# A change to a kernel

A Trainium2 kernel in raw Bass. Each change is traced through the code before it is run; then its result is given, and at the end why.

## The inputs

From the reference program:

~~~python
D_MODEL = 1024
BATCH = 1
SEQ = 2048
DEPTH = 1
GDN_HEAD_DIM = 128
GDN_WIDTH = D_MODEL // 2
GDN_HEADS = GDN_WIDTH // GDN_HEAD_DIM
GDN_CONV = 4
CHUNK = 64
SC_WIDTH = D_MODEL - GDN_WIDTH
SC_GROUPS = 8
SC_CONV = 3
MIX_WIDTH = GDN_WIDTH + SC_WIDTH
IN_COLS = 4 * GDN_WIDTH + 2 * GDN_HEADS + 3 * SC_WIDTH
N_MEM = 256
XATTN_HEADS = 4
XATTN_HEAD_DIM = D_MODEL // XATTN_HEADS
D_FF = ((8 * D_MODEL + 3 * 256 - 1) // (3 * 256)) * 256
EPS = 1e-6
kernel_name = "hybrid_gdn_shortconv_memxattn_block"
_drawn_inputs = setup_inputs
def setup_inputs(seed: int = 0) -> dict:
    key = jax.random.key(seed)
    ks = jax.random.split(key, 24)
    f32 = jnp.float32
    L = DEPTH
    def dense(k, fan_in, shape):
        return jax.random.normal(k, shape, f32) * (fan_in ** -0.5)
    def gain(k, n):
        return 1.0 + 0.02 * jax.random.normal(k, (L, n), f32)
    dt = jnp.exp(jax.random.uniform(ks[5], (L, GDN_HEADS), f32, np.log(1e-3), np.log(1e-1)))
    return {
        "x": jax.random.normal(ks[0], (BATCH, SEQ, D_MODEL), f32),
        "mem": jax.random.normal(ks[1], (BATCH, N_MEM, D_MODEL), f32),
        "norm_mix_g": gain(ks[2], D_MODEL),
        "w_in": dense(ks[3], D_MODEL, (L, D_MODEL, IN_COLS)),
        "conv_qkv_w": dense(ks[4], GDN_CONV, (L, GDN_CONV, 3 * GDN_WIDTH)),
        "a_log": jnp.log(jax.random.uniform(ks[6], (L, GDN_HEADS), f32, 1.0, 16.0)),
        "dt_bias": dt + jnp.log(-jnp.expm1(-dt)),
        "gdn_norm_g": gain(ks[7], GDN_HEAD_DIM),
        "conv_sc_w": dense(ks[8], SC_CONV, (L, SC_CONV, SC_WIDTH)),
        "sc_norm_g": gain(ks[9], SC_WIDTH),
        "w_out": dense(ks[10], MIX_WIDTH, (L, MIX_WIDTH, D_MODEL)),
        "norm_x_g": gain(ks[11], D_MODEL),
        "norm_mem_g": gain(ks[12], D_MODEL),
        "w_xq": dense(ks[13], D_MODEL, (L, D_MODEL, D_MODEL)),
        "w_xk": dense(ks[14], D_MODEL, (L, D_MODEL, D_MODEL)),
        "w_xv": dense(ks[15], D_MODEL, (L, D_MODEL, D_MODEL)),
        "w_xo": dense(ks[16], D_MODEL, (L, D_MODEL, D_MODEL)),
        "norm_ffn_g": gain(ks[17], D_MODEL),
        "w_gate": dense(ks[18], D_MODEL, (L, D_MODEL, D_FF)),
        "w_up": dense(ks[19], D_MODEL, (L, D_MODEL, D_FF)),
        "w_down": dense(ks[20], D_FF, (L, D_FF, D_MODEL)),
        "norm_final_g": 1.0 + 0.02 * jax.random.normal(ks[21], (D_MODEL,), f32),
    }
def setup_inputs(seed=0):
    import zlib
    import numpy as np
    out = dict(_drawn_inputs(seed))
    spreads = {}
    factors = {'gdn_norm_g': 7.845,
     'sc_norm_g': 4.825,
     'norm_x_g': 8.0,
     'norm_mem_g': 8.0,
     'norm_ffn_g': 4.748,
     'norm_final_g': 2.747}
    for name, (base, spread) in spreads.items():
        noise = np.random.default_rng([zlib.crc32(name.encode()), seed]).standard_normal(out[name].shape)
        drawn = base * np.exp(spread * noise) if base else spread * noise
        out[name] = __import__('jax').numpy.asarray(drawn.astype(out[name].dtype))
    for name, factor in factors.items():
        out[name] = (out[name] * factor).astype(out[name].dtype)
    return out
~~~

## The kernel

This version passes the check below. Parts that the changes do not touch are left out, as marked.

~~~python
import concourse.bass as bass
from concourse import mybir
from contextlib import ExitStack
f32 = mybir.dt.float32
f32r = mybir.dt.float32r
ACT = mybir.ActivationFunctionType
ALU = mybir.AluOpType
AX = mybir.AxisListType
P = 128
SEQ = 2048
D = 1024
KT = D // P
# ... lines 13 to 17 left out
NH = 4
HD = 128
# ... lines 20 to 23 left out
FF = 2816
NPAIR = FF // (2 * P)
EPS = 1e-6
LEVELS = 7
# ... lines 28 to 78 left out
STEPS = ["load", "start", "gram", "a1t"] + [f"{x}{l}" for l in range(1, LEVELS) for x in "yx"] + list("wvo")
# ... lines 80 to 84 left out
def block_kernel(nc, x, mem, w_units, w_ab, conv_w, sc_w, a_log, dt_bias, gdn_g, sc_g,
                 g_mix, g_mem, g_x, g_ffn, g_fin, out):
    ctx = ExitStack()
    with ctx:
        cursor = [16512]
        def sb(name, shape, dt=f32, at=None):
            size = 4
            for s in shape[1:]:
                size *= s
            size = (size + 31) // 32 * 32
            if at is None:
                at = cursor[0]
                cursor[0] += size
            else:
                at, at_list = at[0], at
                at_list[0] += size
            assert at + size <= 229344, (name, at + size)
            return nc.alloc_sbuf_tensor_at(name, shape, dt, offset=at)
# ... lines 103 to 111 left out
        even_mask = sb("even_mask", [P, LEVELS - 1, P // 2])
# ... lines 113 to 124 left out
        state = sb("state", [P, NH, HD])
        gate_ab = sb("gate_ab", [P, TT, 8])
        G = {k: sb("gate_" + k, [P, TT, NH]) for k in
             ("t0", "t1", "t2", "t3", "t4", "g", "gc", "beta", "nbeg", "fdec", "elast", "egc")}
# ... lines 129 to 177 left out
        sc_y = sb("sc_y", [P, 2, CH], at=z)
        qk = sb("qk", [P, 2, 2, NH, P], at=z)
        vv = sb("vv", [P, 2, NH, P], at=z)
        kqn = sb("kqn", [P, NH, 2, P], at=z)
        ge = sb("ge", [P, 2, NH, P], at=z)
        diff = sb("diff", [P, NH, P], at=z)
        gcb = sb("gcb", [P, NH, P], at=z)
# ... lines 185 to 197 stand in the diff
        gc_rows = sb("gc_rows", [TT * NH, P], at=[z[0]])
        oo = sb("oo", [P, NH, P], at=z)
        zz = sb("zz", [P, 2, NH, P], at=z)
        rn = sb("rn", [P, 2, NH, P], at=z)
        sq_hi = sb("sq_hi", [P, 2, NH, P], f32r, at=[slot3_lo])
        sq_lo = sb("sq_lo", [P, 2, NH, P], f32r, at=z)
# ... lines 204 to 259 left out
        S = {}
        def sems(names):
            for n in names.split():
                S[n] = sem(n)
        sems("const_in const_made wab_hi_ready wab_lo_ready gain_in")
        sems("raw_ready0 raw_ready1 raw_ready2 prep_raw2 prep_raw3 w_hi_ready w_lo_ready")
        sems("ss_ready ln_ready y_ready nstat xn_ready tr_full0 tr_full1 tr_hi tr_lo0 tr_lo1 "
             "out_stored")
        sems("vm_full pr_full pr_hi pr_lo pr_stored0 pr_stored1 pr_stored2 pr_stored3")
        sems("ab_full0 ab_full1 ab_out abt_full gate_step_dve gate_step_act gate_gc_full")
        for b in range(4):
# ... lines 271 to 281 stand in the diff
        sems("row_full0 row_full1 row_out0 row_out1 h_in0 h_in1 h_in2 h_in3 mix_in0 mix_in1 "
             "mix_hi_ready mix_lo_ready")
        sems("s_full mx_step mx_ready p_exp rs_ready p_ready pt_full pt_hi pt_lo")
        sems("prod_full combined copied silu_ready joined a_made a_stored0 a_stored1")
        def bank(b, n=1):
            return PS[:, b:b + n, :] if n > 1 else PS[:, b, :]
        def flat(ap):
# ... lines 289 to 293 left out
        def r4(ap):
            return ap.rearrange("p (h t) -> p h t", h=NH)
# ... lines 296 to 396 left out
        def gate(name, m):
            return over_tokens(G[name][:, bass.ds(m, 1), :].rearrange("p n h -> p (n h)"))
# ... lines 399 to 415 left out
        def hflat(t):
            return t.rearrange("p h t -> p (h t)")
        def squares_lo(pool, n, hi):
            pool.wait_ge(S["sqh_ready"], n + 1)
            pool.wait_ge(S["nrm_full"], n)
            for a in range(2):
                for hh in range(0, NH, 2):
                    last = pool.tensor_tensor(hflat(sq_lo[:, a, hh:hh + 2, :]),
                                              hflat(rn[:, a, hh:hh + 2, :]),
                                              hflat(hi[:, a, hh:hh + 2, :]).bitcast(f32),
                                              ALU.subtract)
            last.then_inc(S["sql_ready"], 1)
        def decays_pool(pool, n, m, par):
            pool.wait_ge(S["dec_ready"], n + 1)
            pool.tensor_tensor(dec[par][:, 0, :, :], dec[par][:, 0, :, :], gate("beta", m),
                               ALU.mult).then_inc(S["decm_ready"], 1)
            pool.wait_ge(S["decm_ready"], n * 3 + 1)
            pool.wait_ge(S["a1t_full"], n)
            pool.tensor_tensor(am0[:, :, :], dec[par][:, 0, :, :], over_heads(first_mask[:, :]),
                               ALU.mult).then_inc(S["decm_ready"], 1)
            pool.tensor_tensor(dec[par][:, 1, :, :], dec[par][:, 1, :, :], over_heads(upto[:, :]),
                               ALU.mult).then_inc(S["decm_ready"], 1)
        def chunk_pool(pool, half, m, par, j, last, split_lo):
            n = half * TT + m
            n_u = unit(half, U_MIX + j * 3)
            def blocks(l):
                if l == 1:
                    pool.wait_ge(S["a_ready"], n + 1)
                    pool.wait_ge(S["y_full"], n * 6)
                elif l == 2:
                    pool.wait_ge(S["a1t_full"], n + 1)
                else:
                    pool.wait_ge(S["y_full"], n * 6 + l - 2)
# ... lines 449 to 451 left out
                pool.tensor_tensor(am[:, l % 2, :, :].rearrange("p h (m c) -> p h m c", c=c),
                                   even[:, :, :, 0, :],
                                   mask.unsqueeze(1).broadcast_to([P, NH, P // (2 * c), c]),
                                   ALU.mult).then_inc(S["am_ready"], 1)
            for step in STEPS:
# ... lines 457 to 467 left out
                if step == "x6" and not last:
# ... lines 469 to 480 left out
        def gates_act(act, half):
# ... lines 482 to 485 left out
            act.activation(G["t1"][:, :, :], G["t1"][:, :, :], ACT.Exp).then_inc(own, 1)
            act.wait_ge(dve, d + GD["bmin"])
            act.activation(G["beta"][:, :, :], G["beta"][:, :, :], ACT.Exp).then_inc(own, 1)
            act.wait_ge(dve, d + GD["w1"])
            act.activation(G["t3"][:, :, :], G["t2"][:, :, :], ACT.Ln).then_inc(own, 1)
        def gates_act_late(act, half):
# ... lines 492 to 494 left out
            act.activation(G["egc"][:, :, :], G["gc"][:, :, :], ACT.Exp).then_inc(own, 1)
            act.activation(G["elast"][:, :, :], G["t0"][:, :, :], ACT.Exp).then_inc(own, 1)
            act.activation(G["fdec"][:, :, :], G["t1"][:, :, :], ACT.Exp).then_inc(own, 1)
# ... lines 498 to 505 left out
        def store_stage(act, half, j, u, c):
            act.dma_start(qkvz_d[u, bass.ds(j, 1), :, bass.ds(half * HALF + c * CH, CH)]
# ... lines 508 to 519 left out
        def load_qk(act, half, m, par):
            cols = bass.ds(half * HALF + m * P, P)
# ... lines 522 to 525 left out
        def load_v(act, half, m, par):
            cols = bass.ds(half * HALF + m * P, P)
            act.dma_start(vv[:, par, :, :], qkvz_d[2, :, :, cols].rearrange("h p t -> p h t"))\
                .then_inc(S[f"ld{par}"], 16)
        def store_gc(act, half):
            act.wait_ge(S["gate_gc_full"], half * 2 + 2)
            act.activation(gc_rows[:, :], PS[0:TT * NH, 4, 0:P], ACT.Copy)\
                .then_inc(S["gct_ready"], 1)
            act.wait_ge(S["gct_ready"], half + 1)
            act.dma_start(gc_d[bass.ds(half * TT, TT), :].rearrange("m (h t) -> (m h) t", h=NH),
                          gc_rows[:, :]).then_inc(S["gc_stored"], 16)
        def load_gc(act, half, m):
            act.dma_start(gcb[:, :, :].rearrange("p h t -> p (h t)"),
                          gc_d[bass.ds(half * TT + m, 1), :].broadcast_to([P, NH * P]))\
                .then_inc(S["ldg"], 16)
        def load_z(act, half, m, par):
            act.dma_start(zz[:, par, :, :], qkvz_d[3, :, :, bass.ds(half * HALF + m * P, P)]
# ... lines 543 to 553 left out
        def load_third(act, half):
            act.dma_start(mix_third[:, :], mix_d[NH + 2, :, bass.ds(half * HALF, HALF)])\
                .then_inc(S["mix_in0"], 16)
        def load_mix(act, half, kk):
            act.dma_start((mix_first if kk < 2 else mixraw)[:, kk % 2, :],
                          mix_d[(kk + KT // 2) % KT, :, bass.ds(half * HALF, HALF)])\
# ... lines 560 to 564 left out
        def squares(act, half, m, par, first=False):
            n = half * TT + m
            act.wait_ge(S[f"ld{par}"], (n - par) * 24 + (32 if first else 48))
            act.wait_ge(S["kqn_ready"], n * 2)
# ... lines 569 to 571 left out
            act.wait_ge(S["nrm_full"], n)
            act.activation(pair((sq_first if first else sq_hi)[:, :, :, :]), pair(rn[:, :, :, :]),
                           ACT.Copy)\
                .then_inc(S["sqh_ready"], 1)
        def exp_gc(act, half, m, par, first):
            n = half * TT + m
            if first:
                act.wait_ge(S["gc_full"], half + 1)
# ... lines 580 to 583 left out
            act.activation(hflat(ge[:, par, :, :]),
                           bank(7) if first else hflat(gcb[:, :, :]), ACT.Exp)\
                .then_inc(S["egb_ready"], 1)
        def relus(act, n, par, finished):
            act.wait_ge(S["diff_ready"], n + 1)
            act.wait_ge(S["am_ready"], finished * 6)
            act.wait_ge(S["o_full"], finished)
            for i, sign in enumerate((1.0, -1.0)):
                act.activation(hflat(dec[par][:, i, :, :]), hflat(diff[:, :, :]), ACT.Relu,
                               scale=sign).then_inc(S["relu_ready"], 1)
        def exp_decays(act, n, par):
            act.wait_ge(S["relu_ready"], n * 2 + 2)
            act.activation(pair(dec[par][:, :, :, :]), pair(dec[par][:, :, :, :]), ACT.Exp,
                           scale=-1.0).then_inc(S["dec_ready"], 1)
        def ln_norms(act, n, b=6):
            act.wait_ge(S["nrm_full"], n + 1)
# ... lines 600 to 612 left out
        def store_o(act, half, m):
            act.wait_ge(S["oo_ready"], half * TT + m + 1)
            act.dma_start(mix_d[0:NH, :, bass.ds(half * HALF + m * P, P)]
# ... lines 616 to 626 left out
        def store_sc(act, half, j, c):
            act.wait_ge(S["scyn_ready"], (half * 4 + j) * 2 + c + 1)
            act.dma_start(mix_d[bass.ds(j + 4, 1), :, bass.ds(half * HALF + c * CH, CH)]
# ... lines 630 to 641 left out
        def chunk_act(act, half, m, par, j, first, last, split_hi):
            n = half * TT + m
            R = half * 4 + j
            for step in STEPS:
                l = int(step[1]) if step[0] in "yx" else 0
                if step == "gram":
# ... lines 648 to 651 left out
                    if not last:
                        act.wait_ge(S["vt_full"], n)
# ... lines 654 to 659 left out
                if step[0] == "y":
                    act.wait_ge(S["y_full"], n * 6 + l)
                    act.wait_ge(S["xy_full"], n * 6 + l - 1)
                    for e in range(2):
                        half_p = slice(e * 64, e * 64 + 64)
                        act.activation(Ym[half_p, :, half_p],
                                       bank(3)[half_p, 0:2 * P].rearrange("p (q c) -> p q c", q=2)
                                       [:, :, half_p], ACT.Copy).then_inc(S["ym_ready"], 1)
                    act.wait_ge(S["xt_full"], n * 6 + l)
                    act.activation(hflat(Tm[:, :, :]), bank(2 if l == 1 else 5)[:, 0:2 * P],
                                   ACT.Copy).then_inc(S["t_ready"], 1)
                if step == "y6" and not last:
                    ln_norms(act, n + 1)
                if par == 0 and step == "y2":
                    act.wait_ge(S["sc_full0"], R * 3 + 1)
                    act.wait_ge(S["sc_halo_out"], R)
                    act.activation(sc_u[:, 2:2 + CH], bank(0), ACT.Copy).then_inc(S["c_out"], 1)
                if par == 0 and step == "y6":
                    act.wait_ge(S["sc_full1"], R * 3 + 1)
                    act.activation(sc_u[:, 2 + CH:2 + 2 * CH], bank(1), ACT.Copy)\
# ... lines 680 to 705 left out
                    if not last:
                        load_z(act, half, m + 1, 1 - par)
                if step == "y5" and not last:
                    exp_gc(act, half, m + 1, 1 - par, False)
                if step == "x5" and not last:
                    relus(act, n + 1, 1 - par, n)
# ... lines 712 to 720 stand in the diff
                        act.wait_ge(S["sc_full1"], (R + 1) * 3)
                        mix_hi(act, half, 0)
                        act.wait_ge(S["y_stored"], (half * 8 + 6) * 16)
                        load_third(act, half)
                if step == "v":
                    act.wait_ge(S["vn_full"], n + 1)
                    act.wait_ge(S["kv_full"], n)
                    act.activation(hflat(vnew[:, :, :]), bank(3), ACT.Copy)\
                        .then_inc(S["vnew_ready"], 1)
                    if par == 1:
                        sc_squares(act, R, 0)
                if step == "o":
                    act.wait_ge(S["o_full"], n + 1)
                    act.wait_ge(S["ont_full"], n)
                    act.activation(hflat(osq[:, :, :]), bank(4), ACT.Square)\
# ... lines 736 to 745 left out
        def mix_hi(act, half, i):
            for k in range(2):
# ... lines 748 to 751 left out
                act.activation(mix_rows(i)[0][:, k, :], mix_source(i, k), ACT.Copy)\
                    .then_inc(S["mix_hi_ready"], 1)
        def prep_hi(act, item):
            act.wait_ge(S["pr_full"], PREP[item] + 1)
            src, hi, lo = prep_halves(item)
            if item[0] == "p":
                i = int(item[1:])
                act.wait_ge(S[f"pr_stored{i % 4}"], i // 4 * 16)
                act.activation(hi[:, 0:CH], src[:, 0:CH], ACT.Copy).then_inc(S["pr_hi"], 1)
            else:
                act.activation(hi, src, ACT.Copy).then_inc(S["pr_hi"], 1)
# ... lines 763 to 776 left out
        def att_pt_hi(act, half, hp, t):
# ... lines 778 to 784 left out
            act.activation(flat(pt_hi[:, t % 3, :, :]), bank(2 + t % 2), ACT.Copy)\
# ... lines 786 to 833 left out
        def group_hi(act, half, g):
            act.wait_ge(S[f"tr_full{g % 2}"], group_count(half, g) + 1)
            act.activation(group_halves(g)[0], group_out(g), ACT.Copy).then_inc(S["tr_hi"], 1)
        def part_hi(act, half, j, s, k, first=False):
# ... lines 838 to 846 left out
            act.activation(part[k][0][:, :], part_source(s, k), ACT.Copy)\
                .then_inc(S["w_hi_ready"], 1)
        def first_down_hi(act, half, k):
            if k == 1:
                act.wait_ge(S["raw_ready0"], down_loads(half, 0) - 32)
                act.wait_ge(S["prod_full"], prods(half, NPAIR - 1, 1, 0))
                for i in range(2):
                    act.activation(down[0][0][i][:, :], gu_raw[0][i][:, :], ACT.Copy)\
                        .then_inc(S["w_hi_ready"], 1)
            if k == 3:
                act.wait_ge(S["raw_ready0"], down_loads(half, 0))
                act.wait_ge(S["prod_full"], prods(half, NPAIR - 1, 1, 1))
                for i in range(2):
                    act.activation(mid[0][0][i][:, :], mid_raw[0][i][:, :], ACT.Copy)\
                        .then_inc(S["w_hi_ready"], 1)
        def down_hi(act, half, q):
# ... lines 863 to 865 left out
            for i in range(4):
                dst = (down_rows if i < 2 else mid_rows)(q)[0]
                act.activation(dst[i % 2][:, :], down_source(q, i)[:, :], ACT.Copy)\
                    .then_inc(S["w_hi_ready"], 1)
        def gate_up_act(act, half, j, s, following):
# ... lines 871 to 874 left out
            for k in range(SPLITS):
                if k == 1:
                    act.wait_ge(S["prod_full"], prods(half, j, s, 1))
                    act.wait_ge(S[f"a_stored{s}"], 32 * (half * NPAIR + j))
                    act.activation(copied[s][0][:, :], bank(1), ACT.Copy).then_inc(S["copied"], 1)
# ... lines 880 to 884 left out
        def gates_dve(dve, half, late):
# ... lines 886 to 897 left out
            g = {k: v[:, :, :] for k, v in G.items()}
# ... lines 899 to 904 left out
            if late == 2:
                step("nb", lambda: dve.tensor_tensor(g["nbeg"], g["beta"], g["egc"], ALU.mult), 6)
                step("nn", lambda: dve.tensor_scalar(g["nbeg"], g["nbeg"], -1.0, None, ALU.mult))
# ... lines 908 to 917 left out
            step("a", lambda: dve.tensor_tensor(g["t0"], a_in, tile_bias, ALU.add))
# ... lines 919 to 921 left out
            step("w1", lambda: dve.tensor_scalar(g["t2"], g["t1"], 1.0, None, ALU.add), 1)
            step("wm", lambda: dve.tensor_scalar(g["t4"], g["t2"], -1.0, None, ALU.add))
# ... lines 924 to 927 left out
            step("l2", lambda: dve.tensor_tensor(g["t3"], g["t3"], g["g"], ALU.add))
            step("l3", lambda: dve.tensor_tensor(g["t3"], g["t3"], g["t1"], ALU.mult))
            step("sp", lambda: dve.scalar_tensor_tensor(flat(g["t3"]), flat(g["t0"]), 0.0,
                                                        flat(g["t3"]), ALU.max, ALU.add))
            step("g", lambda: dve.tensor_tensor(g["g"], g["t3"], tile_nega, ALU.mult))
            step("b1", lambda: dve.tensor_scalar(g["beta"], g["beta"], 1.0, None, ALU.add), 2)
            step("b2", lambda: dve.reciprocal(g["beta"], g["beta"]))
        def conv_dve(dve, R, j, u, c, g, ci):
# ... lines 936 to 941 left out
            def tap(i):
                return cw[:, bass.ds(j, 1), u, i:i + 1].rearrange("p n k -> p (n k)")
            dve.tensor_scalar(acc, ci[:, c * CH:c * CH + CH], tap(0), None, ALU.mult)\
                .then_inc(S["conv_step"], 1)
            for i in (1, 2):
                dve.wait_ge(S["conv_step"], k + i)
                dve.scalar_tensor_tensor(acc, ci[:, c * CH + i:c * CH + i + CH], tap(i), acc,
                                         ALU.mult, ALU.add).then_inc(S["conv_step"], 1)
            dve.wait_ge(S["conv_step"], k + 3)
            dve.scalar_tensor_tensor(acc, ci[:, c * CH + 3:c * CH + 3 + CH], tap(3), acc,
                                     ALU.mult, ALU.add).then_inc(S["conv_ready"], 1)
        def triangle_g(dve, m, par, finished):
            dve.wait_ge(S["o_full"], finished)
            dve.tensor_tensor(ge[:, par, :, :], over_heads(upto[:, :]), gate("g", m), ALU.mult)\
                .then_inc(S["gu_ready"], 1)
        def differences(dve, half, m, par, first):
            n = half * TT + m
            if first:
                dve.wait_ge(S["gc_full"], half + 1)
            else:
                dve.wait_ge(S["ldg"], gc_loads(half, m))
            dve.wait_ge(S["relu_ready"], n * 2)
            dve.tensor_tensor(diff[:, :, :], r4(bank(7)) if first else gcb[:, :, :],
                              gate("gc", m), ALU.subtract)\
# ... lines 966 to 972 stand in the diff
                                     rn[:, 0, :, :], ALU.mult, ALU.mult)\
                .then_inc(S["kqn_ready"], 1)
            dve.wait_ge(S["egb_ready"], n + 1)
            dve.wait_ge(S["kqn_ready"], n * 2 + 2)
            dve.tensor_tensor(ge[:, par, :, :], ge[:, par, :, :], kqn[:, :, 1, :], ALU.mult)\
                .then_inc(S["qdec_ready"], 1)
# ... lines 979 to 981 left out
        def output_scale(dve, n):
# ... lines 983 to 990 left out
            dve.tensor_scalar(ost["w"][:, :], ost["v"][:, :], -0.5, 1.5, ALU.mult, ALU.add)\
# ... lines 992 to 995 left out
        def outputs_scaled(dve, n):
            dve.wait_ge(S["ostep"], n * 4 + 4)
            dve.tensor_tensor(on[:, :, :], r4(bank(4)), over_tokens(ost["r"][:, :]), ALU.mult)\
                .then_inc(S["on_ready"], 1)
        def output_o(dve, n, m, par):
# ... lines 1001 to 1003 left out
            dve.scalar_tensor_tensor(hflat(oo[:, :, :]), bank(7), gdng[:, 0:1],
                                     hflat(zz[:, par, :, :]), ALU.mult, ALU.mult)\
                .then_inc(S["oo_ready"], 1)
        def even_columns(dve, n, l):
            dve.wait_ge(S["x_ready"], n * LEVELS + l)
            dve.wait_ge(S["xt_full"], n * 6 + l - 1)
            dve.tensor_copy(Xe[:, :, :].rearrange("p q (m c) -> p (q m) c", c=1 << l),
                            even_blocks(Xm[:, :, :], l)).then_inc(S["xe_ready"], 1)
        def sc_tap(dve, R, j, c, i):
            w = scw[:, bass.ds(j, 1), i:i + 1].rearrange("p n k -> p (n k)")
# ... lines 1014 to 1020 left out
            else:
                dve.wait_ge(S[f"sc_step{c}"], R * 3 + i)
                dve.scalar_tensor_tensor(sc_acc[:, c, :], src, w, sc_acc[:, c, :], ALU.mult, ALU.add)\
# ... lines 1024 to 1035 left out
        def sc_normalise(dve, R, j, c):
            dve.wait_ge(S["scr_ready"], R * 2 + c + 1)
            dve.wait_ge(S[f"scy_ready{c}"], R + 1)
            dve.scalar_tensor_tensor(
                sc_y[:, c, :], sc_y[:, c, :], scg[:, bass.ds(j, 1), :].rearrange("p n k -> p (n k)"),
# ... lines 1041 to 1047 left out
        def chunk_dve(dve, half, m, par, j, first, last):
# ... lines 1049 to 1053 left out
            for step in STEPS:
                l = int(step[1]) if step[0] in "yx" else 0
                if step == "gram":
                    if not first:
                        output_scale(dve, n - 1)
                    dve.wait_ge(S["gram_full"], n + 1)
                    dve.wait_ge(S["decm_ready"], n * 3 + 3)
                    dve.tensor_tensor(two(am0[:, :, :]), gram[:, :, :, 0, :], two(am0[:, :, :]),
                                      ALU.mult).then_inc(S["am0_ready"], 1)
                    dve.tensor_tensor(two(A[:, 0, :, :]), gram[:, :, :, 0, :], two(A[:, 0, :, :]),
                                      ALU.mult).then_inc(S["a_ready"], 1)
                if step == "a1t":
# ... lines 1066 to 1068 left out
                    dve.wait_ge(S["vt_full"], n + 1)
                    dve.wait_ge(S["vn_full"], n)
                    dve.tensor_tensor(vb[:, :, :], r4(bank(3)), gate("beta", m), ALU.mult)\
                        .then_inc(S["vb_ready"], 1)
                    dve.wait_ge(S["a1t_full"], n + 1)
                    dve.tensor_tensor(Xm[:, :, :], over_heads(ident[:, :]), r4(bank(2)),
                                      ALU.subtract).then_inc(S["x_ready"], 1)
# ... lines 1076 to 1082 left out
                if step == "y1":
                    dve.tensor_tensor(two(A[:, 1, :, :]), gram[:, :, :, 1, :], two(A[:, 1, :, :]),
                                      ALU.mult).then_inc(S["attn_ready"], 1)
                if step[0] == "x":
                    dve.wait_ge(S["xy_full"], n * 6 + l)
                    dve.wait_ge(S["x_ready"], n * LEVELS + l)
                    dve.tensor_tensor(
                        odd_blocks(Xm[:, :, :], l), odd_blocks(Xm[:, :, :], l),
                        bank(4)[:, 0:NH * P // 2].rearrange("p (m c) -> p m c", c=1 << l),
# ... lines 1092 to 1105 stand in the diff
                    if par == 1:
                        sc_u_product(dve, R, 1)
                if step == "x3" and not first:
                    output_o(dve, n - 1, m - 1, 1 - par)
                if step == "x4":
                    if not last:
                        differences(dve, half, m + 1, 1 - par, False)
# ... lines 1113 to 1119 left out
                if par == 1 and step == "x6":
                    sc_tap(dve, R, j, 1, 2)
                    dve.tensor_copy(sc_halo[:, bass.ds(j, 1), :].rearrange("p n k -> p (n k)"),
                                    sc_u[:, HALF:HALF + 2]).then_inc(S["sc_halo_out"], 1)
                if par == 0 and step == "y6":
                    dve.wait_ge(S["sc_halo_out"], R)
                    dve.tensor_copy(sc_u[:, 0:2], sc_halo[:, bass.ds(j, 1), :]
                                    .rearrange("p n k -> p (n k)")).then_inc(S["sc_halo_in"], 1)
                if step == "x6" and par == 1:
# ... lines 1129 to 1133 left out
                if step == "o":
                    dve.wait_ge(S["osq_ready"], n + 1)
                    dve.tensor_reduce(ost["ss"][:, :], osq[:, :, :], AX.X, ALU.add)\
                        .then_inc(S["ossum_ready"], 1)
                    dve.wait_ge(S["ossum_ready"], n + 1)
                    dve.tensor_scalar(ost["t"][:, :], ost["ss"][:, :], 1.0 / HD, EPS, ALU.mult,
                                      ALU.add).then_inc(S["ost_ready"], 1)
                    dve.wait_ge(S["kv_full"], n + 1)
                    dve.wait_ge(S["s_ready"], n * 4)
                    for hh in range(NH):
                        dve.scalar_tensor_tensor(
                            state[:, hh, :], state[:, hh, :],
                            G["elast"][:, bass.ds(m, 1), hh:hh + 1].rearrange("p n h -> p (n h)"),
                            r4(bank(3))[:, hh, :], ALU.mult, ALU.add).then_inc(S["s_ready"], 1)
        def end_dve(dve, half, add):
# ... lines 1149 to 1152 left out
            add(0)
# ... lines 1154 to 1219 left out
        def weight_sums(dve, half, j, s, first=False):
# ... lines 1221 to 1223 left out
            ops = [("s1", u[:, cols[0]], u[:, cols[1]], ALU.add),
# ... lines 1225 to 1237 left out
        def joins(dve, half, j, s):
            buf = copied[s]
            def join(n, dst, a, k, earlier=0):
# ... lines 1241 to 1243 left out
                dve.tensor_tensor(buf[dst][:, :], buf[a][:, :], bank(k), ALU.add)\
# ... lines 1245 to 1263 left out
        def sums_gc(pe, half, par):
            pe.wait_ge(S["gu_ready"], half + 1)
            nc.tensor.matmul(bank(7), ones[:, :], hflat(ge[:, par, :, :]), start=True, stop=True)\
                .then_inc(S["gc_full"], 1)
        def sums_norm(pe, n, hi=sq_hi, b=6):
            pe.wait_ge(S["sql_ready"], n + 1)
            for i in range(2):
                nc.tensor.matmul(bank(b + i), ones_r[:, :], hflat(hi[:, i, :, :]),
                                 start=True, stop=False)
                last = nc.tensor.matmul(bank(b + i), ones_r[:, :], hflat(sq_lo[:, i, :, :]),
                                        start=False, stop=True)
            last.then_inc(S["nrm_full"], 1)
        def transpose_o(pe, n):
            pe.wait_ge(S["on_ready"], n + 1)
            for hh in range(NH):
                last = nc.tensor.transpose(r4(bank(7))[:, hh, :], on[:, hh, :], ident[:, :])
# ... lines 1280 to 1284 left out
                .then_inc(S["scn_full"], 1)
        def chunk_step_pe(pe, half, m, par, j, step, first, last):
            n = half * TT + m
            R = half * 4 + j
            l = int(step[1]) if step[0] in "yx" else 0
            if step == "start" and first:
                pe.wait_ge(S["diff_ready"], n + 1)
# ... lines 1292 to 1298 stand in the diff
                    t = nc.tensor.transpose(r4(bank(7))[:, hh, :], kqn[:, hh, 0, :], ident[:, :])
                t.then_inc(S["kt_full"], 1)
                for hh in range(NH):
                    t = nc.tensor.matmul(PS[:, 5 + hh // 2, (hh % 2) * 256:(hh % 2 + 1) * 256],
                                         kqn[:, hh, 0, :],
                                         kqn[:, hh, :, :].rearrange("p s t -> p (s t)"),
                                         start=True, stop=True)
                t.then_inc(S["gram_full"], 1)
                pe.wait_ge(S["s_ready"], n * 4)
# ... lines 1308 to 1312 left out
                for hh in range(NH):
                    t = nc.tensor.transpose(r4(bank(3))[:, hh, :], vv[:, par, hh, :], ident[:, :])
                t.then_inc(S["vt_full"], 1)
            if step == "a1t":
                pe.wait_ge(S["am0_ready"], n + 1)
                pe.wait_ge(S["scln_ready"], R * 2 if par == 1 or first else R * 2 - 1)
                for hh in range(NH):
                    t = nc.tensor.transpose(r4(bank(2))[:, hh, :], am0[:, hh, :], ident[:, :])
                t.then_inc(S["a1t_full"], 1)
            if step[0] == "y":
                pe.wait_ge(S["x_ready"], n * LEVELS + l)
                pe.wait_ge(S["am_ready"], n * 6 + l)
                if l == 1:
                    pe.wait_ge(S["vb_ready"], n + 1)
                else:
                    pe.wait_ge(S["ym_ready"], n * 12 + 2 * (l - 1))
                for q in range(2):
                    t = nc.tensor.matmul(
                        bank(3)[:, q * P:(q + 1) * P].rearrange("p (m c) -> p m c", c=1 << l),
                        am[:, l % 2, 2 * q:2 * q + 2, :].rearrange("p h c -> p (h c)"),
                        odd_blocks(Xm[:, 2 * q:2 * q + 2, :], l), start=True, stop=True)
                t.then_inc(S["y_full"], 1)
                pe.wait_ge(S["xe_ready"], n * 6 + l)
                if l == 2:
                    pe.wait_ge(S["attn_ready"], n + 1)
                elif l > 2:
                    pe.wait_ge(S["t_ready"], n * 6 + l - 1)
# ... lines 1340 to 1342 left out
                t.then_inc(S["xt_full"], 1)
            if step[0] == "x":
                pe.wait_ge(S["ym_ready"], n * 12 + 2 * l)
                pe.wait_ge(S["t_ready"], n * 6 + l)
                if l == 1:
                    pe.wait_ge(S["on_ready"], n)
                for q in range(2):
                    t = nc.tensor.matmul(bank(4)[:, q * P:(q + 1) * P], Tm[:, q, :], Ym[:, q, :],
# ... lines 1351 to 1375 stand in the diff
                for hh in range(NH):
                    nc.tensor.matmul(r4(bank(4))[:, hh, :], ge[:, par, hh, :], state[:, hh, :],
                                     start=hh == 0, stop=False)
                pe.wait_ge(S["vnew_ready"], n + 1)
                for hh in range(NH):
                    t = nc.tensor.matmul(r4(bank(4))[:, hh, :], dec[par][:, 1, hh, :],
                                         vnew[:, hh, :], start=False, stop=hh == NH - 1)
                t.then_inc(S["o_full"], 1)
                pe.wait_ge(S["kdec_ready"], n + 1)
                for hh in range(NH):
                    t = nc.tensor.matmul(r4(bank(3))[:, hh, :], kdec[:, hh, :], vnew[:, hh, :],
                                         start=True, stop=True)
                t.then_inc(S["kv_full"], 1)
            if step == "y3" and not first:
                pe.wait_ge(S["kdec_ready"], n + 1)
                transpose_o(pe, n - 1)
            if step == "x5" and not last:
                if first:
                    pe.wait_ge(S["kdec_ready"], n + 1)
# ... lines 1395 to 1458 left out
        def _(sp):
            def load_unit(n, source, slot):
                if not isinstance(n, int) or n >= 2:
                    sp.wait_ge(S["w_lo_ready"], n - 1)
                sp.dma_start(raw[slot][:, :], w_units[bass.ds(source, 1), :, :]
# ... lines 1464 to 1500 left out
            for half in range(NHALF):
# ... lines 1502 to 1512 left out
                for kk in range(KT):
                    load_unit(unit(half, U_OUT + kk), SRC_OUT + kk, kk % 2)
                    if kk == 1:
                        sp.wait_ge(S["vnew_ready"], (half + 1) * TT)
# ... lines 1517 to 1529 left out
                def load_units(dst, sem, first):
                    for i in range(2):
                        sp.dma_start(dst[i][:, :], w_units[bass.ds(first + i, 1), :, :]
# ... lines 1533 to 1537 left out
                def store_a(j, s):
                    made, row = of_f(half, j, s, 2, 2), bass.ds(j * 2 + s, 1)
# ... lines 1540 to 1622 left out
        def _(pool):
# ... lines 1624 to 1637 left out
            pool.memset(state[:, :, :], 0.0).then_inc(made(), 1)
# ... lines 1639 to 1749 left out
        def _(act):
# ... lines 1751 to 1771 left out
            def norm_hi(t, count, b=None):
                b = 4 + 2 * (t % 2) if b is None else b
                act.wait_ge(S[f"tr_full{t % 2}"], count + 1)
                act.activation(act_hi[:, :, t * P:(t + 1) * P],
                               bank(b, 2).rearrange("p b (k t) -> p (b k) t", k=4),
                               ACT.Copy).then_inc(S["tr_hi"], 1)
# ... lines 1778 to 1822 left out
            def x_hi(i):
                t = X_ORDER[i]
                act.wait_ge(S[f"tr_full{i % 2}"], transposed(0, 0) + i // 2 + 1)
                act.activation(act_hi[:, :, t * P:(t + 1) * P],
                               bank(2 * (i % 2), 2).rearrange("p b (k t) -> p (b k) t", k=4),
                               ACT.Copy).then_inc(S["tr_hi"], 1)
# ... lines 1829 to 1855 left out
            for half in range(NHALF):
# ... lines 1857 to 1866 left out
                def qkvz_act(j, final):
                    R = half * NH + j
                    for u in range(4):
                        split_hi(nth_load(half, L_QKVZ + j * 2 + u // 2 + 1, u % 2), (u + 2) % 4, u % 2)
                        for c in range(NCH):
                            g = u * 2 + c
                            b = g % 4
                            if u < 3:
# ... lines 1875 to 1878 left out
                                act.activation(conv_in[u % 2][:, 3 + c * CH:3 + (c + 1) * CH],
                                               bank(b), ACT.Copy).then_inc(S[f"qkvz_out{b}"], 1)
# ... lines 1881 to 2140 left out
        def _(pe):
# ... lines 2142 to 2352 left out
            for half in range(NHALF):
# ... lines 2354 to 2373 left out
                def gc_sums():
                    nc.tensor.matmul(PS[:, 7, 0:TT * NH], upto[:, :], flat(G["g"][:, :, :]),
                                     start=True, stop=True)
                    nc.tensor.matmul(PS[:, 7, TT * NH:2 * TT * NH], ones[:, :],
                                     flat(G["g"][:, :, :]), start=True, stop=True)\
                        .then_inc(S["gate_gc_full"], 1)
                def gc_broadcast():
                    pe.wait_ge(S["gate_step_dve"], half * GATE_DVE + GD["gl"])
                    nc.tensor.transpose(PS[0:TT * NH, 4, 0:P], flat(G["gc"][:, :, :]),
# ... lines 2383 to 2429 left out
                        done += fill
                chunk_pe(0, 0, 0, True, False)
                with pe.Fori(0, 3) as j:
                    chunk_pe(j * 2 + 1, 1, j, False, False)
                    chunk_pe(j * 2 + 2, 0, j + 1, False, False)
                chunk_pe(TT - 1, 1, 3, False, True)
                n = half * TT + TT - 1
# ... lines 2437 to 2443 stand in the diff
                    lo = [mix_rows(i)[1][:, k, :] for k in (0, 1)]
                    final = i == KT // 2 - 1
                    n_u = unit(half, U_OUT + 2 * i)
                    def ready(t, i=i):
                        if t == 0:
                            pe.wait_ge(S["mix_lo_ready"], half * KT + 2 * i + 2)
                        if t == 0 and i == 0:
                            for c in range(NCH):
                                pe.wait_ge(S[f"scy_ready{c}"], (half + 1) * 4)
                        if t == 1 and i == 0:
                            pe.wait_ge(S["s_ready"], (half + 1) * TT * 4)
                            pe.wait_ge(S["scln_ready"], half * 8 + 7)
                            pe.wait_ge(S["vnew_ready"], n + 1)
                    if final:
                        pe.wait_ge(S["oo_ready"], (half + 1) * TT)
                        pe.wait_ge(S["s_ready"], (half + 1) * TT * 4)
# ... lines 2460 to 2477 left out
def _units(inputs):
# ... lines 2479 to 2489 left out
    b, c, hh = (columns(w["w_in"], first + i * width, 4) for i in range(3))
    wo = rows(w["w_out"])
    xq, xo = columns(w["w_xq"], 0, KT), rows(w["w_xo"])
    gate, up, down = columns(w["w_gate"], 0, FF // P), columns(w["w_up"], 0, FF // P), rows(w["w_down"])
    parts = [columns(w["w_xk"], 0, KT), rows(w["w_xv"])]
    parts += [np.stack([q, k, v, z], 1).reshape(-1, P, D)]
    parts += [np.stack([c, hh, b], 1).reshape(-1, P, D)]
# ... lines 2497 to 2499 left out
    parts += [np.concatenate([np.stack([gate, up], 1).reshape(NPAIR, 4, P, D),
# ... lines 2501 to 2532 left out
~~~

## The check

Each version is built for the chip and then run in the instruction-level simulator with its race detector on. The run must end, and the outputs must be finite and agree with the reference within bounds. A version can fail by a data race, a semaphore race, a deadlock, NaN or inf, wrong values, a read of memory that it has not written, or a refusal by the build. The simulator fills memory that was never written with NaN and refuses most reads of bytes that still belong to an earlier tile.

## Change 1, to the kernel above

~~~diff
--- before.py
+++ after.py
@@ -185,13 +185,13 @@
         dec = [sb("dec0", [P, 2, NH, P], at=z), sb("dec1", [P, 2, NH, P], at=[slot3])]
         am0 = sb("am0", [P, NH, P], at=z)
         am = sb("am", [P, 2, NH, P // 2], at=z)
-        kbg = sb("kbg", [P, NH, P], at=z)
+        z[0] += NH * P * 4
         kdec = sb("kdec", [P, NH, P], at=z)
         vb = sb("vb", [P, NH, P], at=z)
         Xm = sb("Xm", [P, NH, P], at=z)
         Xe = sb("Xe", [P, 2, P], at=z)
         Tm = sb("Tm", [P, 2, P], at=z)
-        wt = sb("wt", [P, NH, P], at=z)
+        z[0] += NH * P * 4
         vnew = sb("vnew", [P, NH, P], at=z)
         osq = sb("osq", [P, NH, P], at=z)
         on = osq
@@ -271,11 +271,11 @@
             sems(f"qkvz_full{b} qkvz_out{b}")
         sems("halo_in conv_step conv_ready halo_out stage_ready st_stored0 st_stored1")
         sems("gct_ready gc_stored ldg ld0 ld1 ldz0 ldz1 sq_ready sqh_ready sql_ready rln_ready rn_ready gu_ready diff_ready egb_ready relu_ready "
-             "dec_ready decm_ready am0_ready am_ready kqn_ready qdec_ready kbg_ready "
-             "kdec_ready vb_ready a_ready attn_ready x_ready xe_ready t_ready ym_ready wt_ready vnew_ready "
+             "dec_ready decm_ready am0_ready am_ready kqn_ready qdec_ready vrest_ready "
+             "kdec_ready vb_ready a_ready attn_ready x_ready xe_ready t_ready ym_ready vnew_ready "
              "s_ready osq_ready ossum_ready ost_ready oln_ready oy_ready ostep on_ready oo_ready "
              "o_stored")
-        sems("gc_full nrm_full kt_full vt_full gram_full a1t_full y_full xy_full xt_full w_full "
+        sems("gc_full nrm_full kt_full vt_full gram_full a1t_full y_full xy_full xt_full ks_full "
              "vn_full o_full kv_full ont_full")
         sems("sc_full0 sc_full1 scn_full c_out u_ready sc_halo_in sc_halo_out sc_step0 sc_step1 "
              "scy_ready0 scy_ready1 scsq_ready scln_ready scr_ready scyn_ready y_stored")
@@ -712,9 +712,6 @@
                 if step == "x6" and not last:
                     exp_norms(act, n + 1)
                 if step == "w":
-                    act.wait_ge(S["w_full"], n + 1)
-                    act.wait_ge(S["vn_full"], n)
-                    act.activation(hflat(wt[:, :, :]), bank(7), ACT.Copy).then_inc(S["wt_ready"], 1)
                     if not last:
                         exp_decays(act, n + 1, 1 - par)
                     else:
@@ -966,7 +963,7 @@
                 .then_inc(S["diff_ready"], 1)
         def normalise(dve, n, par):
             dve.wait_ge(S["rn_ready"], n + 1)
-            dve.wait_ge(S["gram_full"], n)
+            dve.wait_ge(S["ks_full"], n)
             dve.tensor_tensor(kqn[:, :, 0, :], qk[:, par, 1, :, :], rn[:, 1, :, :], ALU.mult)\
                 .then_inc(S["kqn_ready"], 1)
             dve.scalar_tensor_tensor(kqn[:, :, 1, :], qk[:, par, 0, :, :], HD ** -0.5,
@@ -1092,14 +1089,19 @@
                         ALU.subtract).then_inc(S["x_ready"], 1)
                     if l < LEVELS - 1:
                         even_columns(dve, n, l + 1)
+                if step == "x6":
+                    dve.wait_ge(S["ks_full"], n + 1)
+                    for hh in range(NH):
+                        last_rest = dve.scalar_tensor_tensor(
+                            vb[:, hh, :], r4(bank(7))[:, hh, :],
+                            G["nbeg"][:, bass.ds(m, 1), hh:hh + 1].rearrange("p n h -> p (n h)"),
+                            vb[:, hh, :], ALU.mult, ALU.add)
+                    last_rest.then_inc(S["vrest_ready"], 1)
                 if step == "x1":
-                    dve.wait_ge(S["kt_full"], n + 1)
-                    dve.wait_ge(S["w_full"], n)
-                    dve.tensor_tensor(kbg[:, :, :], r4(bank(7)), gate("nbeg", m), ALU.mult)\
-                        .then_inc(S["kbg_ready"], 1)
                     if par == 0 and not first:
                         sc_normalise(dve, R - 1, j - 1, 0)
                 if step == "x2":
+                    dve.wait_ge(S["kt_full"], n + 1)
                     dve.wait_ge(S["kv_full"], n)
                     dve.tensor_tensor(kdec[:, :, :], r4(bank(7)), gate("fdec", m), ALU.mult)\
                         .then_inc(S["kdec_ready"], 1)
@@ -1292,7 +1294,7 @@
                 sums_norm(pe, n, sq_first, 5)
             if step == "gram":
                 pe.wait_ge(S["kqn_ready"], n * 2 + 2)
-                pe.wait_ge(S["wt_ready"], n)
+                pe.wait_ge(S["vrest_ready"], n)
                 if first:
                     pe.wait_ge(S["egb_ready"], n + 1)
                 for hh in range(NH):
@@ -1351,25 +1353,22 @@
                                          start=True, stop=True)
                 t.then_inc(S["xy_full"], 1)
             if step == "w":
-                pe.wait_ge(S["x_ready"], (n + 1) * LEVELS)
-                pe.wait_ge(S["kbg_ready"], n + 1)
+                pe.wait_ge(S["s_ready"], n * 4)
                 if last:
                     pe.wait_ge(S["oo_ready"], n)
                 else:
                     pe.wait_ge(S["rln_ready"], n + 2)
                 for hh in range(NH):
-                    t = nc.tensor.matmul(r4(bank(7))[:, hh, :], kbg[:, hh, :], Xm[:, hh, :],
+                    t = nc.tensor.matmul(r4(bank(7))[:, hh, :], kqn[:, hh, 0, :], state[:, hh, :],
                                          start=True, stop=True)
-                t.then_inc(S["w_full"], 1)
+                t.then_inc(S["ks_full"], 1)
             if step == "v":
                 pe.wait_ge(S["ym_ready"], (n + 1) * 12)
-                pe.wait_ge(S["wt_ready"], n + 1)
-                pe.wait_ge(S["s_ready"], n * 4)
+                pe.wait_ge(S["x_ready"], (n + 1) * LEVELS)
+                pe.wait_ge(S["vrest_ready"], n + 1)
                 for hh in range(NH):
-                    nc.tensor.matmul(r4(bank(3))[:, hh, :], Xm[:, hh, :], vb[:, hh, :],
-                                     start=True, stop=False)
-                    t = nc.tensor.matmul(r4(bank(3))[:, hh, :], wt[:, hh, :], state[:, hh, :],
-                                         start=False, stop=True)
+                    t = nc.tensor.matmul(r4(bank(3))[:, hh, :], Xm[:, hh, :], vb[:, hh, :],
+                                         start=True, stop=True)
                 t.then_inc(S["vn_full"], 1)
             if step == "o":
                 pe.wait_ge(S["qdec_ready"], n + 1)
@@ -2437,7 +2436,7 @@
                 def outputs_left():
                     pe.wait_ge(S["attn_ready"], n + 1)
                     sc_sums(pe, half * 4 + 3, 1, 6)
-                    pe.wait_ge(S["wt_ready"], n + 1)
+                    pe.wait_ge(S["vrest_ready"], n + 1)
                     transpose_o(pe, n)
                 for i in range(KT // 2):
                     hi = [mix_rows(i)[0][:, k, :] for k in (0, 1)]
~~~

### Trace

1. Diff in order.
   - Buffers: `kbg` and `wt` become bare cursor steps of `NH * P * 4` bytes in `z`.
   - Semaphores: `kbg_ready`, `wt_ready` and `w_full` go; `vrest_ready` and `ks_full` come.
   - ACT step `w`: the waits on `w_full` and `vn_full` and the copy of bank 7 into `wt` go.
   - `normalise`: the wait on `gram_full` becomes `ks_full`.
   - DVE: a new `x6` block updates `vb` from bank 7 and `nbeg`; the `kbg` product at `x1` goes; `kt_full` moves to `x2`.
   - PE `gram`: waits on `vrest_ready` in place of `wt_ready`.
   - PE `w`: now multiplies `kqn` by `state` into bank 7. PE `v`: one product per head into bank 3.
   - `outputs_left`: `vrest_ready` replaces `wt_ready`.

2. Space. NH*P*4 = 4*128*4 = 2048 bytes per partition, exactly the size that `sb("kbg", [P, NH, P])` took (a multiple of 32). Every later address in `z` is unchanged, so the layout does not move, `gc_rows` and other overlays included.

3. Do the values agree? Old: w[d,t] = sum_s kbg[s,d] Xm[s,t], with kbg[s,d] = k[s,d]*nbeg[s]; then vn[t,e] = sum_s Xm[s,t] vb[s,e] + sum_d w[d,t] state[d,e]. Regrouped: vn = sum_s Xm[s,t] (vb[s,e] + nbeg[s]*sum_d k[s,d] state[d,e]). New `w`: `kqn[:, hh, 0, :]` is [d, s] as the stationary operand, `state[:, hh, :]` is [d, e], so bank 7 holds [s, e]. The DVE op is bank 7 * nbeg + vb, and `v` multiplies by Xm. `nbeg` already carries the sign (`"nn"` multiplies by -1.0) and egc (`"nb"`). The scalar `G["nbeg"][:, m, hh]` is [P, 1] by token s, the partition axis of the output. The algebra is equal.

4. Operand legality. `scalar_tensor_tensor(vb, bank 7, nbeg, vb, mult, add)` has one PSUM tensor input, one SBUF tensor and a pointer scalar, as in the `state` update with `elast`. The PSUM page of the Trainium skill allows a VectorE instruction one tensor input from PSUM; this holds. Matmul operands `kqn` and `state` are both f32. The output is 512 fp32 columns, one bank.

5. Does DVE read `vb` at `x6` before its own write at `a1t` is complete? The Vector page of the Trainium skill warns that a same-engine read after write needs a semaphore. Chain: the `a1t` write incs `vb_ready`; PE `y1` has `pe.wait_ge(S["vb_ready"], n + 1)`; PE later issues `w` with inc `ks_full`; DVE waits `ks_full >= n + 1`. For n=0 this is vb_ready 1, ks_full 1; for n=7, 8 and 8. Ordered.

6. Are the four `vb` ops covered by one increment on the last? They write disjoint heads, and the PSUM page states that VectorE's queue is strict FIFO. PE `v` waits `vrest_ready >= n + 1`, then reads all of `vb`. The next overwrite at `a1t` of chunk n+1 waits `vn_full >= n + 1`. No other reader of `vb` lies between. Closed both ways.

7. Bank 7, first writer to last. `gram` writes the k transpose; DVE reads it at `x2` after the moved `kt_full` wait and incs `kdec_ready`. PE `y3` waits `kdec_ready`, then `transpose_o`; `output_o` reads at `x3`. At `x5` the sums for n+1 go to banks 6 and 7; ACT `ln_norms` reads them. PE `w` waits `rln_ready >= n + 2`, or `oo_ready >= n` for the last chunk. So `w` writes after its predecessor's reader. DVE reads the result at `x6`; the next `gram` waits `vrest_ready >= n` under its own n, and `outputs_left` waits `vrest_ready >= n + 1`. Each place where ACT's read released the bank now names DVE's read.

8. Could the dropped `kt_full` at `x1` expose something? In the `x1` block only `sc_normalise` remains, and it touches no bank 7 operand. The old `w_full >= n` wait there is subsumed by `ks_full >= n` passed at the preceding `x6`.

9. `kqn` and `state`. `w` now reads `kqn` later than gram, so its overwrite needs more than `gram_full`: `normalise` for chunk n waits `ks_full >= n`, the previous chunk's `w`. PE matmuls complete in order, so gram's reads are included. `state`: `w` waits `s_ready >= n*4`, all four heads of the previous update (n=1: 4; n=15: 60). The next update waits `kv_full >= n + 1`, issued later on PE. For n=0 `state` is the Pool memset under `const_made`; `gram` already precedes, and the old `v` read it under `s_ready >= 0` too. PE's wait on `const_made` is in the part left out.

10. `v` in bank 3. `ym_ready >= (n+1)*12` releases y6's halves; `x_ready >= (n+1)*7` now sits here and covers the final Xm (initial subtract plus six updates). `s_ready >= n*4`, releasing the previous kv, was passed at `w` on the same queue. Each head is start and stop in one matmul, so a later head's bit clearing destroys no open sum.

11. Is there a cycle around the new DVE wait? DVE `x6` waits PE `w`; PE `w` follows PE `x6`, which needs `ym_ready` and `t_ready` from ACT `y6`, and `xe_ready >= n*6+6` from DVE `x5`. `rln_ready >= n + 2` comes from ACT `y6`, after `nrm_full`, which rests on Pool and ACT squares and `kqn_ready` of chunk n. None needs DVE past the new wait. `x_ready`'s seventh increment is issued before it, and `w` no longer waits for it. `normalise(n+1)` needs `rn_ready`, from ACT `x6`; its `ks_full >= n + 1` is satisfied by the same `w`. Filler work on PE between `x6` and `w` is left out; the visible short-conv consumers at par 0 are on ACT (`y2`, `y6`).

12. What did ACT lose with `w_full` and `vn_full`? `exp_decays` for n+1 writes `dec[1 - par]`, already guarded in `relus` by `o_full >= n` and `am_ready >= n*6`, plus its own `relu_ready`. In the last chunk `mix_hi` and `load_third` may run earlier; they wait `sc_full1`, `y_stored` and lines left out. Whether their destinations overlay chunk buffers is not printed, so no failure follows from the page. At `v`, ACT waits `vn_full >= n + 1` again.

13. Weighing. The riskiest new access is the DVE read of bank 7 and in-place update of `vb` at `x6`; `ks_full` before it and `vrest_ready` at `gram`, `v` and `outputs_left` after it close both sides. The remaining doubt is the early `mix_hi` in the last chunk. The forecast is that the version passes.

Verdict before the run: it passes the check (chance of passing: 83 in 100).

### Result

The version passed the check. It also gave the right result on a Trainium2 chip.

## Why change 1 passed

A near version failed with a data race:

~~~text
RaceCondition: Single-core race (core 0)
WRITE(h_112) without proper synchronization with prior op READ(osq_155) which is DVE instruction #546, but this WRITE is only synchronized with DVE instructions through #541. The current op is SDMA packets on HWDGE queue of SP (qSPDynamicHW) engines 0,1,2,3,4,5,6,7,8,9,10,11,12,13,14,15 (#79 on engine 0).
Prior Instruction I-7334 : DVE TensorReduce wait:S[osq_ready]>=8 out=[dt.float32@ost_ss_163_set:[[4, 128], [1, 4]]] in=[dt.float32@osq_155_set:[[512, 128], [128, 4], [1, 128]]] op=AluOpType.add axis=AxisListType.X  update:S[ossum_ready]++1
[cut]
~~~

From that version to this one:

~~~diff
--- before.py
+++ after.py
@@ -186,4 +186,5 @@
         am0 = sb("am0", [P, NH, P], at=z)
         am = sb("am", [P, 2, NH, P // 2], at=z)
+        z[0] += NH * P * 4
         kdec = sb("kdec", [P, NH, P], at=z)
         vb = sb("vb", [P, NH, P], at=z)
@@ -191,4 +192,5 @@
         Xe = sb("Xe", [P, 2, P], at=z)
         Tm = sb("Tm", [P, 2, P], at=z)
+        z[0] += NH * P * 4
         vnew = sb("vnew", [P, NH, P], at=z)
         osq = sb("osq", [P, NH, P], at=z)
~~~

The easiest thing to break was the layout of `z`. Dropping the tiles `kbg` and `wt` would move every later buffer in `z` down: `kdec` through `Tm` by 2048 bytes, `vnew`, `osq` and what follows by 4096. The two lines `z[0] += NH * P * 4` keep each at its old address, since NH*P*4 = 4*128*4 = 2048 bytes is what each removed tile took.

The near version lacks just these two lines. Its message names a write to `h_112` by a DMA on the SP queue against the DVE `TensorReduce` that reads `osq_155`, waiting `osq_ready` >= 8, the last chunk of a half. The write was ordered with DVE only through #541; the reduce is #546. So with `osq` lowered by 4096 bytes, the overlay `h` met bytes whose reader the load's waits do not cover. The printed load path waits `vnew_ready` at `(half + 1) * TT`, which precedes step `o`; that this is the load concerned is likely, as the tile `h` and its load are not printed.

The recurrence itself holds by regrouping, with `ks_full` before the DVE read of bank 7 and `vrest_ready` before its reuse. The rule, from message and code: overlaid buffers that different engines or queues use need a wait covering the last reader and the last writer of the bytes they share.

The trace in hindsight. The forecast was right. Step 2 decided it: two skips of 2048 bytes leave every later address unchanged, which is what the near version lacked; it did not foresee which overlay would clash. Steps 5 to 7 and 9 close the new `vb`, bank 7, `kqn` and `state` accesses with printed waits. Steps 9, 11 and 12 rested partly on left-out lines: the wait on `const_made`, the filler work on PE, and the destinations of `mix_hi` and `load_third`. The result settles these doubts for the simulator, and the chip run gave the right result. Step 13 ranked the DVE update of `vb` as riskiest; the near run shows that the layout was a place where a near version of this change did break.

To carry over. When a tile is removed from a cursor-allocated region that other tiles overlay, check that every later offset stays put, or recheck the waits of each overlay against the last readers and writers of the bytes it now covers.
